# A change to a kernel

A Trainium2 kernel in Tile. Each change is traced through the code before it is run; then its result is given, and at the end why.

## The inputs

From the reference program:

~~~python
D_MODEL = 1024
BATCH = 1
SEQ = 2048
DEPTH = 1
HEAD_DIM = 64
BLOCK = 128
SWA_Q_HEADS = 8
SWA_KV_HEADS = 2
SWA_GROUP = SWA_Q_HEADS // SWA_KV_HEADS
WINDOW = 128
SWA_WIDTH = SWA_Q_HEADS * HEAD_DIM
KV_WIDTH = SWA_KV_HEADS * HEAD_DIM
LRU_WIDTH = D_MODEL // 4
LRU_BLOCKS = 8
LRU_BLOCK_W = LRU_WIDTH // LRU_BLOCKS
CONV_WIDTH = 4
LRU_C = 8.0
FOX_HEADS = 4
FOX_WIDTH = FOX_HEADS * HEAD_DIM
D_MIX = SWA_WIDTH + LRU_WIDTH + FOX_WIDTH
OFF_KA = SWA_WIDTH
OFF_VA = OFF_KA + KV_WIDTH
OFF_XB = OFF_VA + KV_WIDTH
OFF_GB = OFF_XB + LRU_WIDTH
OFF_QC = OFF_GB + LRU_WIDTH
OFF_KC = OFF_QC + FOX_WIDTH
OFF_VC = OFF_KC + FOX_WIDTH
OFF_FC = OFF_VC + FOX_WIDTH
IN_COLS = OFF_FC + FOX_HEADS
IN_SPLITS = (OFF_KA, OFF_VA, OFF_XB, OFF_GB, OFF_QC, OFF_KC, OFF_VC, OFF_FC)
N_GROUPS = 4
EXPERTS_PER_GROUP = 4
N_EXPERTS = N_GROUPS * EXPERTS_PER_GROUP
TOP_K = 2
D_EXPERT = 256
EPS = 1e-6
F32 = jnp.float32
kernel_name = 'hymba_style_hybrid_swa_rglru_fox_hmoe_adaln'
~~~

The reference program's inputs, by name, type and shape:

~~~text
x: float32 [1, 2048, 1024]
c: float32 [1, 1024]
w_mod: float32 [1, 1024, 6144]
b_mod: float32 [1, 6144]
norm_mix: float32 [1, 1024]
norm_ffn: float32 [1, 1024]
w_in: float32 [1, 1024, 2052]
w_out: float32 [1, 1024, 1024]
out_gain: float32 [1, 1024]
sinks: float32 [1, 8]
conv_w: float32 [1, 4, 256]
conv_b: float32 [1, 256]
lru_wa: float32 [1, 8, 32, 32]
lru_ba: float32 [1, 256]
lru_wx: float32 [1, 8, 32, 32]
lru_bx: float32 [1, 256]
lru_lam: float32 [1, 256]
fox_bf: float32 [1, 4]
w_router_group: float32 [1, 1024, 4]
b_router_group: float32 [1, 4]
w_router_expert: float32 [1, 1024, 16]
b_router_expert: float32 [1, 16]
w_gate: float32 [1, 16, 1024, 256]
w_up: float32 [1, 16, 1024, 256]
w_down: float32 [1, 16, 256, 1024]
norm_final: float32 [1024]
~~~

## The kernel

This version passes the check below. Parts that the changes do not touch are left out, as marked.

~~~python
import numpy as np
from contextlib import ExitStack
import concourse.bass as bass
import concourse.bacc as _bacc
import concourse.tile as _tile
from concourse import mybir as _mybir
from concourse._compat import with_exitstack
from concourse.bass_utils import run_bass_kernel_spmd as _run
F32 = _mybir.dt.float32
F32R = _mybir.dt.float32r
BF16 = _mybir.dt.bfloat16
I32 = _mybir.dt.int32
AF = _mybir.ActivationFunctionType
ALU = _mybir.AluOpType
AX = _mybir.AxisListType
PSUM = bass.MemoryType.PSUM
DRAM = bass.MemoryType.DRAM
D = 1024
S = 2048
NT = S // 128
NC = S // 512
KD = D // 128
NV = 6 * 64 + 4
NE = 16
NG = 4
NL = NE + NG
EPS = 1e-6
NEG = -1.0e30
def bview(ap, parts=128):
    return bass.AP(tensor=ap.tensor, offset=ap.offset, ap=[[0, parts]] + [list(a) for a in ap.ap][1:])
@with_exitstack
def tile_kernel(ctx, tc, A, out, dbg=None):
    nc = tc.nc
    dbg = dbg or {}
    pers = ctx.enter_context(tc.tile_pool(name="pers", bufs=1))
    dram = ctx.enter_context(tc.tile_pool(name="dram", bufs=1, space=DRAM))
    ps = ctx.enter_context(tc.tile_pool(name="ps", bufs=2, space=PSUM))
    V, G, ACT, PE, SP = nc.vector, nc.gpsimd, nc.scalar, nc.tensor, nc.sync
    def f32(ap):
        return ap.bitcast(F32)
    def mm(o, l, r, first, last):
        PE.matmul(o, l, r, start=first, stop=last)
    qa_d = dram.tile([2, 512, S], F32, name="qa_d")
    ka_d = dram.tile([2, 128, S], F32, name="ka_d")
    qc_d = dram.tile([2, 256, S], F32, name="qc_d")
    kc_d = dram.tile([2, 256, S], F32, name="kc_d")
    v_d = dram.tile([S, 768], F32, name="v_d")
    cum_d = dram.tile([4, S], F32, name="cum_d")
    y_d = dram.tile([8, 128, S], F32, name="y_d")
    mod_d = dram.tile([4, D], F32, name="mod_d")
    x1_d = dram.tile([S + 256, D], F32, name="x1_d")
    h2_d = dram.tile([S + 128, D], F32, name="h2_d")
    list_d = dram.tile([NL * S, 2], I32, name="list_d")
    jmp = pers.tile([128, 128], F32, name="jmp")
    G.iota(jmp, pattern=[[1, 128]], base=0, channel_multiplier=-1, allow_small_or_imprecise_dtypes=True)
    ident = pers.tile([128, 128], F32, name="ident")
    V.tensor_scalar(ident, jmp, 0.0, None, op0=ALU.is_equal)
    ones = pers.tile([128, 128], F32, name="ones")
    V.memset(ones, 1.0)
    rp = ctx.enter_context(tc.tile_pool(name="rp", bufs=1, reuse_waits="tile"))
    def rt(i, dt, *shape):
        return rp.tile([128] + list(shape), dt, name=f"R{i}", tag=f"R{i}")
    def bank(tag):
        return ps.tile([128, 512], F32, name=tag, tag=tag, bufs={"sc": 3, "tp": 3, "pv": 2}[tag])
    def rsqrt(pool, v, r, n, tag):
        t = pool.tile([128, n], I32, name=tag + "_t", tag=tag + "_t")
        V.tensor_scalar(t, v.bitcast(I32), 1, None, op0=ALU.logical_shift_right)
        V.tensor_scalar(r.bitcast(I32), t, -1.0, 1597463007.0, op0=ALU.mult, op1=ALU.add)
        u = pool.tile([128, n], F32, name=tag + "_u", tag=tag + "_u")
        for _ in range(3):
            V.tensor_tensor(u, r, r, op=ALU.mult)
            V.scalar_tensor_tensor(u, u, -0.5, v, op0=ALU.mult, op1=ALU.mult)
            V.scalar_tensor_tensor(r, u, 1.5, r, op0=ALU.add, op1=ALU.mult)
    def softplus_neg(pool, z, o, n, tag):
        a = pool.tile([128, n], F32, name=tag + "_a", tag=tag + "_a")
        b = pool.tile([128, n], F32, name=tag + "_b", tag=tag + "_b")
        s2 = pool.tile([128, n], F32, name=tag + "_s2", tag=tag + "_s2")
# ... lines 78 to 89 left out
    def split(hi, lo, src, lo_eng=None):
        return (ACT.activation(hi, src, AF.Copy),
                (lo_eng or V).tensor_tensor(lo, src, f32(hi), op=ALU.subtract))
    H = S // 2
    with ExitStack() as p1:
        wk = p1.enter_context(tc.tile_pool(name="wk1", bufs=2, reuse_waits="tile"))
        hp = p1.enter_context(tc.tile_pool(name="hT", bufs=1, reuse_waits="tile"))
        hT = [[[rt(c * 8 + x * 4 + i, F32R, 2, 512) for i in range(4)] for x in range(2)] for c in range(2)]
        def hhi(c, k, sl=slice(None)):
            return hT[c][0][k // 2][:, k % 2, sl]
        def hlo(c, k, sl=slice(None)):
            return hT[c][1][k // 2][:, k % 2, sl]
        wnum = [0]
        AB = hp.tile([128, 16], F32, name="AB")
        halo = hp.tile([128, 2, 3], F32, name="halo")
        hlast = hp.tile([128, 2], F32, name="hlast")
        clast = hp.tile([32, 1], F32, name="clast")
        wg = hp.tile([128, 2, 2, 128], F32, name="wg")
        sp4 = hp.tile([128, 2], F32, name="sp4")
        sp8 = hp.tile([128, 2], F32, name="sp8")
        ca = hp.tile([128, KD], F32, name="ca")
        cT = hp.tile([128, KD], F32, name="cT")
        gm = hp.tile([128, KD], F32, name="gm")
        convp = hp.tile([128, 2, 5], F32, name="convp")
        lrub = hp.tile([128, 2, 3], F32, name="lrub")
        bf = hp.tile([128, 4], F32, name="bf")
# ... lines 116 to 121 left out
        def w_load(i, q=SP):
            w = wk.tile([128, KD, 128], F32, name="wraw")
            q.dma_start(w, A["w_inT"][i])
            return w
        def w_split(w, lo_eng=None):
            o = 16 + wnum[0] % 4 * 2
            wnum[0] += 1
            hi, lo = rt(o, F32R, KD, 128), rt(o + 1, F32R, KD, 128)
            split(hi, lo, w, lo_eng)
            return hi, lo
        xq = {}
        def x_load(hf, c, pool=wk, q=SP):
            xq[hf, c] = []
            for t in range(4):
                x = pool.tile([128, D], F32, name="x", bufs=4)
                r0 = hf * H + c * 512 + t * 128
                q.dma_start(x, A["x"][r0:r0 + 128, :])
                xq[hf, c].append(x)
        def x_norm(hf, c):
            ssq = wk.tile([128, 4], F32, name="ssq")
            rs = wk.tile([128, 4], F32, name="rs")
            for t, x in enumerate(xq[hf, c]):
                sq = wk.tile([128, D], BF16, name="sq", bufs=1)
                ACT.activation(sq, x, AF.Square, accum_out=ssq[:, t:t + 1])
            V.tensor_scalar(ssq, ssq, 1.0 / D, EPS, op0=ALU.mult, op1=ALU.add)
            rsqrt(wk, ssq, rs, 4, "rq")
            for t, x in enumerate(xq[hf, c]):
                G.tensor_scalar(x, x, rs[:, t:t + 1], 1.0, op0=ALU.mult, op1=ALU.mult)
        def x_k(hf, c, k, lo_eng=None):
            p = bank("tp")
            for t, x in enumerate(xq[hf, c]):
                PE.transpose(p[:, t * 128:(t + 1) * 128], x[:, k * 128:(k + 1) * 128], ident)
            h = wk.tile([128, 512], F32, name="hraw")
            if hf or c:
                V.tensor_scalar(h, p, AB[:, 8 + k:9 + k], AB[:, k:k + 1], op0=ALU.mult, op1=ALU.add)
            else:
                ACT.activation(h, p, AF.Identity, scale=AB[:, 8 + k:9 + k], bias=AB[:, k:k + 1])
            split(hhi(c, k), hlo(c, k), h, lo_eng or (G if k % 2 else V))
        ACT.activation(ca, cT, AF.Silu)
        wt = []
        lp = p1.enter_context(tc.tile_pool(name="lru", bufs=2, reuse_waits="tile"))
        x01 = ExitStack()
        xp = x01.enter_context(tc.tile_pool(name="x01", bufs=1, reuse_waits="tile"))
        with tc.tile_pool(name="mod", bufs=1, reuse_waits="tile") as mp:
            bm = mp.tile([128, 16], F32, name="bm")
# ... lines 167 to 171 left out
            for q in range(4):
                ac = mp.tile([128, 2, 256], F32, name="ac", bufs=2)
                for k in range(KD):
                    w = mp.tile([128, 2, 256], F32, name="wm", bufs=5)
# ... lines 176 to 192 left out
            sp = mp.tile([128, 2], F32, name="sp")
# ... lines 194 to 200 left out
        def proj(wh, wl, c):
            p = bank("sc")
            for k in range(KD):
                mm(p, wh[:, k, :], hhi(c, k), k == 0, False)
                mm(p, wh[:, k, :], hlo(c, k), False, False)
                mm(p, wl[:, k, :], hhi(c, k), False, k == KD - 1)
            return p
        lt = {}
        def xb_evac(c, h, p):
            b = lp.tile([128, 515], F32, name="xb", bufs=4)
            lt["xb", c, h] = b
            V.tensor_copy(b[:, 0:3], halo[:, h, :])
            ACT.activation(b[:, 3:515], p, AF.Copy)
            V.tensor_copy(halo[:, h, :], b[:, 512:515])
        def gb_evac(c, h, p):
            b = lp.tile([128, 512], F32, name="gb", bufs=4)
            lt["gb", c, h] = b
            ACT.activation(b, p, AF.Gelu_apprx_tanh)
        def lru_a(c, h):
            xb = lt["xb", c, h]
            xc = lp.tile([128, 512], F32, name="xc")
            lt["xc", c, h] = xc
            V.tensor_scalar(xc, xb[:, 0:512], convp[:, h, 0:1], convp[:, h, 4:5], op0=ALU.mult, op1=ALU.add)
            for k in range(1, 4):
                V.scalar_tensor_tensor(xc, xb[:, k:k + 512], convp[:, h, k:k + 1], xc, op0=ALU.mult, op1=ALU.add)
        def lru_b(c, h):
            ra = lp.tile([128, 512], F32, name="ra")
            lt["ra", c, h] = ra
            for g, dst in ((0, ra), (1, lt["xb", c, h][:, 0:512])):
                p = bank("pv")
                mm(p, wg[:, h, g, :], lt["xc", c, h], True, True)
                ACT.activation(dst, p, AF.Sigmoid, bias=lrub[:, h, g:g + 1])
        def lru_c(hf, c):
            tts = [lp.tile([128, 512], F32, name="tt") for h in range(2)]
            for h in range(2):
                ACT.activation(tts[h], lt["ra", c, h], AF.Tanh, scale=sp4[:, h:h + 1])
                ACT.activation(lt["ra", c, h], lt["ra", c, h], AF.Exp, scale=sp8[:, h:h + 1])
            for h in range(2):
                ACT.activation(tts[h], tts[h], AF.Sqrt, scale=-1.0)
            for h in range(2):
                tt, ra, xc, gb = tts[h], lt["ra", c, h], lt["xc", c, h], lt["gb", c, h]
                V.tensor_tensor(xc, xc, lt["xb", c, h][:, 0:512], op=ALU.mult)
                V.scalar_tensor_tensor(tt, ra, 1.0, tt, op0=ALU.add, op1=ALU.mult)
                V.tensor_tensor(xc, xc, tt, op=ALU.mult)
# ... lines 245 to 249 left out
        def mod_sec(sec):
            ac = wk.tile([128, D], F32, name="ac", bufs=1)
            G.memset(ac, 0.0)
            G.dma_start(ac[0:1, :], A["b_mod"][:, sec * D:(sec + 1) * D])
            for k in range(KD):
                w = wk.tile([128, D], F32, name="x", bufs=4)
                SP.dma_start(w, A["w_mod"][k * 128:(k + 1) * 128, sec * D:(sec + 1) * D])
                V.scalar_tensor_tensor(ac, w, ca[:, k:k + 1], ac, op0=ALU.mult, op1=ALU.add)
            return ac
        def mod_out(sec, ac):
            for n in range(2):
                sl = slice(n * 512, (n + 1) * 512)
                p = bank("pv")
                mm(p[0:32, :], ones[:, 0:32], ac[:, sl], True, True)
                r = wk.tile([1, 512], F32, name="hraw")
                ACT.activation(r, p[0:1, :], AF.Copy)
                if sec == 4:
                    g2 = wk.tile([1, 512], F32, name="hraw")
                    G.dma_start(g2, A["norm_ffn"][:, sl])
                    V.scalar_tensor_tensor(r, r, 1.0, g2, op0=ALU.add, op1=ALU.mult)
                G.dma_start(mod_d[sec - 2:sec - 1, sl], r)
        jobs = [(ka_d, 0, 1.0, 8)] + [(qa_d, i, 0.125, 9 + i) for i in range(4)] + \
               [(kc_d, 0, 1.0, 4), (kc_d, 1, 1.0, 5), (qc_d, 0, 0.125, 6), (qc_d, 1, 0.125, 7)]
        NJ = len(jobs)
        def wv_k(k):
            wv = vp.tile([128, NV], F32, name="wv", bufs=2)
            SP.dma_start(wv, A["w_vf"][k * 128:(k + 1) * 128, :])
            split(wvh[:, k, :], wvl[:, k, :], wv)
        for hf in range(2):
# ... lines 279 to 302 left out
            if hf == 0:
                x01.close()
                vp = p1.enter_context(tc.tile_pool(name="vf", bufs=1, reuse_waits="tile"))
                wvh = vp.tile([128, KD, NV], F32R, name="wvh")
                wvl = vp.tile([128, KD, NV], F32R, name="wvl")
            acs = {}
            for j, (dst, ct, scl, _) in enumerate(jobs):
# ... lines 310 to 314 left out
                for c in range(2):
                    p = proj(wh, wl, c)
                    hi = wk.tile([128, 512], F32R, name="ehi")
                    lo = wk.tile([128, 512], F32R, name="elo")
# ... lines 319 to 339 left out
            fz = vp.tile([128, 8, 4], F32, name="fz")
            if hf == 0:
                wt = []
            for t in range(8):
# ... lines 344 to 351 left out
                v = vp.tile([128, 6, 2, 64], F32R, name="v", bufs=2)
# ... lines 353 to 366 left out
            lf = vp.tile([128, 8, 32], F32, name="lf")
            V.memset(lf, 0.0)
            lz = vp.tile([128, 32], F32, name="lz")
            softplus_neg(vp, fz.rearrange("p t h -> p (t h)"), lz, 32, "spf")
            V.tensor_copy(lf[:, :, 0:4], lz.rearrange("p (t h) -> p t h", h=4))
            zz = vp.tile([32, 4, 128], F32, name="zz")
            V.memset(zz, 1.0)
            V.memset(zz[:, :, 0:1], 0.0)
            for c in range(2):
# ... lines 376 to 378 left out
                ls = wk.tile([32, 512], F32, name="ehi")
                V.tensor_tensor_scan(ls, zz.rearrange("p t k -> p (t k)"), p[0:32, :], 0.0, op0=ALU.mult, op1=ALU.add)
                l3 = ls.rearrange("p (t k) -> p t k", k=128)
                of = vp.tile([32, 5], F32, name="of")
# ... lines 383 to 385 left out
                cs = wk.tile([32, 4, 128], F32, name="elo")
# ... lines 387 to 389 left out
    with ExitStack() as p2:
        wa = p2.enter_context(tc.tile_pool(name="wk2a", bufs=1, reuse_waits="tile"))
        wk = p2.enter_context(tc.tile_pool(name="wk2", bufs=2, reuse_waits="tile"))
        wc = p2.enter_context(tc.tile_pool(name="wk2c", bufs=1, reuse_waits="tile"))
        cmask = wk.tile([128, 128], F32, name="cmask", bufs=1)
        V.tensor_scalar(cmask, jmp, 0.0, NEG, op0=ALU.is_gt, op1=ALU.mult)
        sink = wk.tile([128, 8], F32, name="sink", bufs=1)
        G.dma_start(sink, bview(A["sinks"]))
        SK = [[rt(i * 2 + x, F32R, 2, 384) for x in range(2)] for i in range(2)]
        SV = [rt(4 + i, F32R, 3, 256) for i in range(2)]
        bias = [rt(6 + i, F32, 4, 256) for i in range(2)]
        SQ = [[rt(8 + i * 2 + kv, F32R, 4, 256) for kv in range(2)] for i in range(2)]
        SY = [rt(12 + i, F32, 4, 256) for i in range(2)]
        ST = [rt(14 + i, F32, 4, 256) for i in range(2)] + [wa.tile([128, 4, 256], F32, name="st2")]
        HD = [[rt(16 + 2 * i + x, F32R, 1024) for x in range(2)] for i in range(4)] + \
             [[wa.tile([128, 1024], F32R, name=f"hd{x}") for x in range(2)]]
        ROW = [[p.tile([128, n], F32, name=f"row{i}_{r}") for r in range(4)] for i, p, n in ((0, wa, 1536), (1, wc, 2048))]
# ... lines 407 to 414 left out
        def pv_acc(pv, v, p, n0, first, last):
            npv[0] += 1
            if npv[0] % WHOLE == 0:
                w = wk.tile([128, 512], F32R, name="ptlo", bufs=3)
                ACT.activation(f32(w[:, n0:]), p[:, n0:], AF.Copy)
                PE.matmul(pv[:, n0:], f32(v), f32(w[:, n0:]), start=first, stop=last, skip_group_check=True)
                return
            hi = wk.tile([128, 512], F32R, name="pthi", bufs=3)
            lo = wk.tile([128, 512], F32R, name="ptlo", bufs=3)
            split(hi[:, n0:], lo[:, n0:], p[:, n0:])
            PE.matmul(pv[:, n0:], v, hi[:, n0:], start=first, stop=False, skip_group_check=True)
            PE.matmul(pv[:, n0:], v, lo[:, n0:], start=False, stop=last, skip_group_check=True)
        def swa_load(b):
            kt, vt, qt = SK[b % 2], SV[b % 2], SQ[b % 2]
            t0 = b * 256
            o = 0 if b else 128
            for x in range(2):
                for r in (0, 64):
                    SP.dma_start(f32(kt[x][r:r + 64, :, o:]),
                                 ka_d[x][:, t0 - 128 + o:t0 + 256].rearrange("(v c) t -> c v t", c=64))
                for kv in range(2):
                    SP.dma_start(f32(qt[kv][x * 64:x * 64 + 64]),
                                 qa_d[x][kv * 256:kv * 256 + 256, t0:t0 + 256].rearrange("(h c) t -> c h t", c=64))
            SP.dma_start(f32(vt[:, o // 128:, :]), v_d[t0 - 128 + o:t0 + 256, 0:256].rearrange("(t p) c -> p t c", p=128))
        def swa_unit(n, kv):
# ... lines 440 to 443 left out
            mx = wk.tile([128, 4], F32, name="mx", bufs=4)
            rs = wk.tile([128, 4], F32, name="rsum", bufs=4)
            es = wk.tile([128, 4], F32, name="es", bufs=4)
# ... lines 447 to 473 left out
            tmp = wk.tile([128, 2, 128], F32, name="ytmp")
# ... lines 475 to 481 left out
        def swa_step(weight=None):
            if weight is not None:
                swa_next[1] += weight * 32.0 / SWA_SPAN
            while swa_next[0] < 32 and (weight is None or swa_next[0] < swa_next[1]):
                u = swa_next[0]
                swa_next[0] += 1
                if u % 4 == 0 and u < 28:
                    swa_load(u // 4 + 1)
                swa_unit(u // 2, u % 2)
        def fox_load(h, c, i):
            q = wk.tile([128, 512], F32R, name="fq")
# ... lines 493 to 502 left out
            SP.dma_start(b, bview(cum_d[h:h + 1, sl]))
            return q, kh, kl, v, b
        def fox_row(hb, i):
            c, r = i // 4, i % 4
            q = hb[c][0][:, r * 128:(r + 1) * 128]
            row = ROW[c % 2][r]
            bd = wk.tile([128, 128], F32, name="bd")
            mx = wk.tile([128, 2], F32, name="fmx", bufs=4)
# ... lines 511 to 530 left out
            rs = wk.tile([128, 1], F32, name="frs", bufs=4)
# ... lines 532 to 534 left out
            swa_step(0.5 * (i + 1) / 4)
            return row
        def fox_out(h, c, hb, rows):
            pv = bank("pv")
# ... lines 539 to 547 left out
            tmp = wk.tile([128, 512], F32, name="ftmp", bufs=1)
            yo = wk.tile([128, 512], F32, name="fyo", bufs=1)
            r = (h % 2) * 64
            q = 64 - r
            ACT.activation(tmp[r:r + 64], pv[q:q + 64], AF.Copy)
            V.tensor_tensor(yo[r:r + 64], pv[r:r + 64], tmp[r:r + 64], op=ALU.add)
            SP.dma_start(y_d[6 + h // 2][r:r + 64, c * 512:(c + 1) * 512], yo[r:r + 64])
        SWA_SPAN = 112.0
        WHOLE = 3
        gate_m = wa.tile([128, D], F32, name="gate_m")
        og = wk.tile([128, 8], F32, name="og", bufs=1)
        SP.dma_start(gate_m, bview(mod_d[0:1, :]))
        SP.dma_start(og, A["out_gainT"])
        def wo_prep(k):
            raw = wa.tile([128, D], F32, name="woraw", bufs=2)
            SP.dma_start(raw, A["w_out"][k * 128:(k + 1) * 128, :])
            V.scalar_tensor_tensor(raw, raw, og[:, k:k + 1], gate_m, op0=ALU.mult, op1=ALU.mult)
            wo.append((rt(2 * k, F32R, D), rt(2 * k + 1, F32R, D)))
            split(*wo[k], raw, G)
        wo = []
        li = wa.tile([128, NL, 16, 2], I32, name="woraw", bufs=2)
        V.memset(li, 0)
        G.iota(li[:, 0:NE, :, 0], pattern=[[0, NE], [0, 16]], base=S, channel_multiplier=1)
        G.iota(li[:, NE:NL, :, 0], pattern=[[0, NG], [0, 16]], base=S + 128, channel_multiplier=1)
        zt = wa.tile([128, D], F32, name="woraw", bufs=2)
        V.memset(zt, 0.0)
        def init_lists():
            for e in range(NL):
                SP.dma_start(list_d[e * S:(e + 1) * S, :].rearrange("(p j) w -> p (j w)", p=128),
                             li[:, e].rearrange("p j w -> p (j w)"))
            SP.dma_start(h2_d[S:S + 128, :], zt)
            SP.dma_start(x1_d[S:S + 128, :], zt)
            SP.dma_start(x1_d[S + 128:S + 256, :], zt)
# ... lines 581 to 583 left out
        before = None
# ... lines 585 to 606 left out
    WR = [rt(16 + i, F32, 1024) for i in range(6)]
    def w_fetch(e):
        for k in range(KD):
            w = WR[k // 2].rearrange("p (k g c) -> p k g c", k=2, g=2)
            SP.dma_start(w[:, k % 2, 0, :], A["w_gate"][e, k * 128:(k + 1) * 128, :])
            SP.dma_start(w[:, k % 2, 1, :], A["w_up"][e, k * 128:(k + 1) * 128, :])
        for k in range(2):
            SP.dma_start(WR[4 + k], A["w_down"][e, k * 128:(k + 1) * 128, :])
    def w_splits(W):
        for k in range(KD):
            w = WR[k // 2].rearrange("p (k c) -> p k c", k=2)
            r = split(W[0][k // 2][:, k % 2, :], W[1][k // 2][:, k % 2, :], w[:, k % 2, :], G if k % 2 else V)
        g = r[1]
        for k in range(2):
            r = split(W[2][k], W[3][k], WR[4 + k])
        return r + (g,)
    with ExitStack() as p3:
        cn = p3.enter_context(tc.tile_pool(name="p3c", bufs=1, reuse_waits="tile"))
        wk = p3.enter_context(tc.tile_pool(name="p3w", bufs=2, reuse_waits="tile"))
# ... lines 626 to 628 left out
        wr = cn.tile([128, KD, 20], F32, name="wr")
        SP.dma_start(wr, A["w_rtT"])
        br = cn.tile([128, 20], F32, name="br")
        SP.dma_start(br, bview(A["b_rt"]))
        io4 = cn.tile([128, 4], F32, name="io4")
        G.iota(io4, pattern=[[1, 4]], base=-4, channel_multiplier=0, allow_small_or_imprecise_dtypes=True)
        io16 = cn.tile([128, 16], F32, name="io16")
        G.iota(io16, pattern=[[1, 16]], base=-16, channel_multiplier=0, allow_small_or_imprecise_dtypes=True)
        MM = [cn.tile([128, 4, 3, NL], F32, name=f"MM{i}") for i in range(2)]
# ... lines 638 to 640 left out
        ebase = cn.tile([128, NL], F32, name="ebase")
        G.iota(ebase, pattern=[[S, NL]], base=0, channel_multiplier=0, allow_small_or_imprecise_dtypes=True)
        vals = cn.tile([128, NT, 3, 2], I32, name="vals")
        V.memset(vals, 0)
        G.iota(vals[:, :, :, 0], pattern=[[128, NT], [0, 3]], base=0, channel_multiplier=1)
        before = cn.tile([128, 128], F32, name="before")
        V.tensor_scalar(before, jmp, 0.0, None, op0=ALU.is_gt)
        cumM = cn.tile([128, NL], F32, name="cumM")
        V.memset(cumM, 0.0)
        inv = cn.tile([128, 3], F32, name="inv")
        V.memset(inv[:, 0:1], 1.0 / 512)
        V.memset(inv[:, 1:3], 1.0 / 256)
        GRP = ((0, 4), (4, 6), (6, 8))
        CH = (3, 3, 3, 3, 2, 1, 1)
# ... lines 655 to 657 left out
        def stats(t0, n):
            pst = bank("tp")
            for i in range(n):
                t = t0 + i
                r0 = t * 128
                yt = wk.tile([128, 8, 128], F32, name="yr", bufs=3)
                SP.dma_start(yt, y_d[:, :, r0:r0 + 128].rearrange("c p t -> p c t"))
                yh = wk.tile([128, 8, 128], F32R, name="yh", bufs=4)
                yl = wk.tile([128, 8, 128], F32R, name="yl", bufs=4)
                yhl[t] = yh, yl
                split(yh, yl, yt, G)
                sq = wk.tile([128, 8, 128], F32, name="sq3", bufs=1)
                ACT.activation(sq, yt, AF.Square)
                sg = wk.tile([128, 4, 128], F32, name="sg", bufs=1)
# ... lines 672 to 676 left out
            v3 = wk.tile([128, n, 3], F32, name=f"v3_{n}")
# ... lines 678 to 680 left out
            r3 = wk.tile([128, n * 3], F32, name=f"r3_{n}")
# ... lines 682 to 684 left out
        def out_proj(t):
            r0 = t * 128
            x = wk.tile([128, D], F32, name="x3")
            SP.dma_start(x, A["x"][r0:r0 + 128, :])
            x1 = wk.tile([128, D], F32, name="x1", bufs=5)
# ... lines 690 to 703 left out
        def router(t0, n):
            def small(m, name):
                return wk.tile([128, 4, m], F32, name=name, tag="r_" + name)[:, 0:n, :]
            def bc(ap, m):
                return ap.to_broadcast([128, n, m])
            ss = small(1, "ss").rearrange("p t o -> p (t o)")
            rs = small(1, "rs").rearrange("p t o -> p (t o)")
            for i in range(n):
                junk = wk.tile([128, D], F32, name="sq3", bufs=1)
# ... lines 713 to 716 left out
            for i in range(n):
                r0 = (t0 + i) * 128
                h2 = wk.tile([128, D], F32, name="h2")
# ... lines 720 to 722 left out
                hT = wk.tile([128, KD, 128], F32, name="hT3")
# ... lines 724 to 730 left out
            def first_max(p, m, io, oh, w):
                c, j = small(w, "fc"), small(1, "fj")
                V.tensor_tensor(c, p, bc(m, w), op=ALU.is_ge)
                V.tensor_tensor(c, c, bc(io.unsqueeze(1), w), op=ALU.mult)
                V.tensor_reduce(j, c, axis=AX.X, op=ALU.min)
                V.tensor_tensor(oh, bc(io.unsqueeze(1), w), bc(j, w), op=ALU.is_equal)
            lg = small(20, "lg")
            V.tensor_tensor(lg, pl[:, 0:n * 20].rearrange("p (t e) -> p t e", e=20), bc(br.unsqueeze(1), 20), op=ALU.add)
            M = MM[len(batches) % 2][:, 0:n]
            batches.append(t0)
            m = small(3, "m")
            ohg = M[:, :, 2, 16:20]
            V.tensor_reduce(m[:, :, 0:1], lg[:, :, 0:4], axis=AX.X, op=ALU.max)
            first_max(lg[:, :, 0:4], m[:, :, 0:1], io4, ohg, 4)
            pen = small(4, "pen")
            V.tensor_scalar(pen, ohg, -NEG, NEG, op0=ALU.mult, op1=ALU.add)
            em, em2 = small(16, "em"), small(16, "em2")
            V.tensor_tensor(em.rearrange("p t (g l) -> p t g l", g=4), lg[:, :, 4:20].rearrange("p t (g l) -> p t g l", g=4),
                            pen.unsqueeze(3).to_broadcast([128, n, 4, 4]), op=ALU.add)
            V.tensor_reduce(m[:, :, 1:2], em, axis=AX.X, op=ALU.max)
            first_max(em, m[:, :, 1:2], io16, M[:, :, 0, 0:16], 16)
            V.scalar_tensor_tensor(em2, M[:, :, 0, 0:16], NEG, em, op0=ALU.mult, op1=ALU.add)
            V.tensor_reduce(m[:, :, 2:3], em2, axis=AX.X, op=ALU.max)
            first_max(em2, m[:, :, 2:3], io16, M[:, :, 1, 0:16], 16)
            Ms, cp = small(NL, "Ms"), small(NL, "cp")
            V.tensor_reduce(Ms, M.rearrange("p t s e -> p t e s"), axis=AX.X, op=ALU.add)
            V.tensor_copy(cp[:, 0, :], cumM)
            for i in range(1, n):
                V.tensor_tensor(cp[:, i, :], cp[:, i - 1, :], Ms[:, i - 1, :], op=ALU.add)
            V.tensor_tensor(cumM, cp[:, n - 1, :], Ms[:, n - 1, :], op=ALU.add)
            pr = bank("pv")
            mm(pr[:, 0:n * NL], before, Ms.rearrange("p t e -> p (t e)"), True, False)
            mm(pr[:, 0:n * NL], ones, cp.rearrange("p t e -> p (t e)"), False, True)
            pr = pr[:, 0:n * NL].rearrange("p (t e) -> p t e", e=NL)
            fl, row = small(NL, "fl"), small(NL, "row")
            V.tensor_scalar(fl, pr, -63.5, 1.0 / 128, op0=ALU.add, op1=ALU.mult)
            V.scalar_tensor_tensor(row, pr, 16.0, bc(ebase.unsqueeze(1), NL), op0=ALU.mult, op1=ALU.add)
            V.tensor_scalar(fl, fl, 12582912.0, None, op0=ALU.add)
            V.tensor_scalar(fl, fl, -12582912.0, -2047.0, op0=ALU.add, op1=ALU.mult)
            V.tensor_tensor(row, row, fl, op=ALU.add)
            jk = wk.tile([128, 4, 3, NL], F32, name="jk")[:, 0:n]
            V.tensor_tensor(jk, M, row.unsqueeze(2).to_broadcast([128, n, 3, NL]), op=ALU.mult)
            df = small(3, "df")
            V.tensor_reduce(df, jk, axis=AX.X, op=ALU.add)
            di = wk.tile([128, 4, 3], I32, name="di")[:, 0:n]
            V.tensor_copy(di, df)
            ex, sm, pp, sw = small(21, "ex"), small(2, "sm"), small(2, "pp"), small(1, "sw")
            V.tensor_tensor(ex[:, :, 0:4], lg[:, :, 0:4], bc(m[:, :, 0:1], 4), op=ALU.subtract)
            V.tensor_tensor(ex[:, :, 4:20], em, bc(m[:, :, 1:2], 16), op=ALU.subtract)
            V.tensor_tensor(ex[:, :, 20:21], m[:, :, 2:3], m[:, :, 1:2], op=ALU.subtract)
            ACT.activation(ex, ex, AF.Exp)
            V.tensor_reduce(sm[:, :, 0:1], ex[:, :, 0:4], axis=AX.X, op=ALU.add)
            V.tensor_reduce(sm[:, :, 1:2], ex[:, :, 4:20], axis=AX.X, op=ALU.add)
            V.reciprocal(sm, sm)
            V.tensor_copy(pp[:, :, 0:1], sm[:, :, 1:2])
            V.tensor_tensor(pp[:, :, 1:2], ex[:, :, 20:21], sm[:, :, 1:2], op=ALU.mult)
            V.tensor_tensor(sw, pp[:, :, 0:1], pp[:, :, 1:2], op=ALU.add)
            V.reciprocal(sw, sw)
            V.tensor_tensor(sw, sw, sm[:, :, 0:1], op=ALU.mult)
            V.tensor_tensor(vals[:, t0:t0 + n, 0:2, 1].bitcast(F32), pp, bc(sw, 2), op=ALU.mult)
            for i in range(n):
                for s in range(3):
                    d = G.indirect_dma_start(out=list_d[:, :],
                                             out_offset=bass.IndirectOffsetOnAxis(ap=di[:, i, s:s + 1], axis=0),
                                             in_=vals[:, t0 + i, s, :], in_offset=None)
                    tc.declare_no_dep(d.ins, group="places", reason="each place is written once")
                    tc.add_to_no_dep_group("places", d.ins)
                    placed.append(d.ins)
        starts = [sum(CH[:i]) for i in range(len(CH))]
        stats(0, CH[0])
        w_fetch(0)
        for c, n in enumerate(CH):
            for i in range(n):
                out_proj(starts[c] + i)
                if i == 0 and c + 1 < len(CH):
                    stats(starts[c + 1], CH[c + 1])
            router(starts[c], n)
        W0 = [[rt(i * 4 + j, F32R, 2, 512) for j in range(4)] for i in range(2)] + \
             [[rt(8 + i * 2 + j, F32R, D) for j in range(2)] for i in range(2)]
        w_splits(W0)
        pc = bank("pv")
        mm(pc[:, 0:NL], ones, cumM, True, True)
        ci = pers.tile([1, NL], I32, name="ci")
        V.tensor_copy(ci, pc[0:1, 0:NL])
        for e in range(NL):
            nreg.append(nc.values_load(ci[0:1, e:e + 1], min_val=0, max_val=S))
    with ExitStack() as p4:
        wp = p4.enter_context(tc.tile_pool(name="p4w", bufs=2, reuse_waits="tile"))
        wk = p4.enter_context(tc.tile_pool(name="p4k", bufs=1, reuse_waits="tile"))
        yp = p4.enter_context(tc.tile_pool(name="p4y", bufs=2, reuse_waits="tile"))
        xh = [wk.tile([128, KD, 128], F32R, name=f"xh{i}") for i in range(3)]
        xl = [wk.tile([128, KD, 128], F32R, name=f"xl{i}") for i in range(3)]
        xg = [wk.tile([128, D], F32, name=f"xg{i}") for i in range(4)]
        for i in (3, 0, 1, 2):
            V.memset(xg[i], 0.0)
        LT = [wk.tile([128, NT, 2], I32, name=f"LT{i}") for i in range(4)]
        X5 = [wk.tile([128, D], F32, name=f"X5{i}") for i in range(4)]
        LG = [wk.tile([128, NT, 2], I32, name=f"LG{i}") for i in range(2)]
        PI = [wk.tile([128, 1], I32, name=f"PI{i}") for i in range(4)]
        hid = [wk.tile([128, 256], F32, name=f"hid{i}") for i in range(2)]
        hh = [wk.tile([128, 2, 128], F32R, name=f"hh{i}") for i in range(2)]
        hl = [wk.tile([128, 2, 128], F32R, name=f"hl{i}") for i in range(2)]
        W = [W0, [[wk.tile([128, 2, 512], F32R, name=f"w1{i}{j}") for j in range(4)] for i in range(2)] +
             [[rt(12 + i * 2 + j, F32R, D) for j in range(2)] for i in range(2)]]
        gate_f, nf = rt(22, F32, D), rt(23, F32, D)
        last_add = {}
        lists = []
        pend, got, nx = [], [], [0]
        def list_load(dst, e):
            i = SP.dma_start(dst.rearrange("p j w -> p (j w)"), list_d[e * S:(e + 1) * S, :].rearrange("(p j) w -> p (j w)", p=128))
            if len(lists) < 3:
                for d in placed:
                    tc.add_manual_dep(i.ins, d.name, _mybir.DependencyInfo(
                        _mybir.DependencyClass.Sync, _mybir.DependencyReason.DATA), reason="all places written")
            lists.append(e)
        def gather(dst, idx):
            G.indirect_dma_start(out=dst, out_offset=None, in_=h2_d[:, :],
                                 in_offset=bass.IndirectOffsetOnAxis(ap=idx, axis=0), bounds_check=S - 1, oob_is_err=False)
        def x_T(src, i):
            for hf in range(2):
                p = bank("tp")
                for k in range(4):
                    PE.transpose(p[:, k * 128:(k + 1) * 128], src[:, (hf * 4 + k) * 128:(hf * 4 + k + 1) * 128], ident)
                sl = slice(hf * 4, hf * 4 + 4)
                split(xh[i][:, sl, :], xl[i][:, sl, :], p.rearrange("p (k t) -> p k t", k=4))
        def split_h(i):
            p = bank("tp")
            for k in range(2):
                PE.transpose(p[:, k * 128:(k + 1) * 128], hid[i][:, k * 128:(k + 1) * 128], ident)
            return split(hh[i], hl[i], p[:, 0:256].rearrange("p (k t) -> p k t", k=2))
        def down(w, idx, g, i=1, yo=None):
            if yo is None:
                yo = yp.tile([128, D], F32, name="yo", bufs=3)
            for n in range(2):
                sl = slice(n * 512, (n + 1) * 512)
                pd = bank("sc")
                for k in range(2):
                    mm(pd, hh[i][:, k, :], w[2][k][:, sl], k == 0, False)
                    mm(pd, hh[i][:, k, :], w[3][k][:, sl], False, False)
                    mm(pd, hl[i][:, k, :], w[2][k][:, sl], False, k == 1)
                v = V.tensor_tensor(yo[:, sl], pd, gate_f[:, sl], op=ALU.mult)
            a = G.indirect_dma_start(out=x1_d[:, :], out_offset=bass.IndirectOffsetOnAxis(ap=idx, axis=0),
                                     in_=yo, in_offset=None, compute_op=ALU.add)
            if g:
                tc.declare_no_dep(a.ins, group=f"fin{g - 1}", reason="tokens of another group")
            tc.add_to_no_dep_group(f"add{g}", a.ins)
            last_add[g] = a.ins
            return v, a
        def after(ins):
            c = ExitStack()
            for i in ins:
                c.enter_context(tc.issue_after(i.ins))
            return c
        def gates(e, t):
            w, lt, xi = W[e % 2], LT[e % 4], 0 if t == 0 else 2 - t % 2
            pg = bank("pv")
            for k in range(KD):
                wh, wl = w[0][k // 2][:, k % 2, :], w[1][k // 2][:, k % 2, :]
                mm(pg, xh[xi][:, k, :], wh, k == 0, False)
                mm(pg, xh[xi][:, k, :], wl, False, False)
                mm(pg, xl[xi][:, k, :], wh, False, k == KD - 1)
            h = hid[min(t, 1)]
            a = ACT.activation(h, pg[:, 0:256], AF.Silu)
            V.scalar_tensor_tensor(h, h, lt[:, t, 1:2].bitcast(F32), pg[:, 256:512], op0=ALU.mult, op1=ALU.mult)
            return a
        def body(e):
            lt = LT[e % 4]
            if e + 3 < NE:
                list_load(LT[(e + 3) % 4], e + 3)
            if e and e % 4 == 0:
                list_load(LG[(e // 4 - 1) % 2], NE + e // 4 - 1)
            if e == NE - 1:
                list_load(LG[(NG - 1) % 2], NL - 1)
            with tc.If(nreg[e] > 256):
                gather(xg[1], lt[:, 2, 0:1])
            gates(e, 0)
            if e:
                split_h(1)
            x_T(xg[0], 1)
            if e + 1 < NE:
                gather(xg[0], LT[(e + 1) % 4][:, 1, 0:1])
            last = ()
            if e:
                last = down(W[(e - 1) % 2], PI[(e - 1) % 4], (e - 1) // 4)
            last += split_h(0)
            gates(e, 1)
            if e + 1 < NE:
                x_T(xg[3], 0)
                if e + 2 < NE:
                    gather(xg[3], LT[(e + 2) % 4][:, 0, 0:1])
            end = down(W[e % 2], lt[:, 0, 0:1], e // 4, 0)
            if e + 1 < NE:
                tc.keep_in_program_order(V.tensor_copy(PI[e % 4], lt[:, 1, 0:1]))
                w_splits(W[(e + 1) % 2])
                if e + 2 < NE:
                    w_fetch(e + 2)
            if e >= 4:
                g = e // 4 - 1
                now = list(pend)
                pend.clear()
                with after(last):
                    for f in now:
                        fin_calc(*f)
                    if e % 4 and e < NE - 1:
                        for u in range(2 * (e % 4) - 2, 2 * (e % 4)):
                            pend.append(fin_get(g, u))
                if e == NE - 1:
                    end += split_h(1) + down(W[e % 2], lt[:, 1, 0:1], e // 4, yo=WR[2])
                if e == NE - 1:
                    return now
                with after(end):
                    for f in now:
                        fin_put(*f)
                    if e == NE - 2:
                        for u in (4, 5):
                            pend.append(fin_get(g, u, WR[u - 4]))
        def chain(e, t):
            if t < NT:
                lt = LT[e % 4]
                with tc.If(nreg[e] > t * 128):
                    if t + 1 < NT:
                        with tc.If(nreg[e] > (t + 1) * 128):
                            gather(xg[2 - t % 2], lt[:, t + 1, 0:1])
                    if e < NE - 1:
                        split_h(1)
                    x_T(xg[1] if t % 2 == 0 else xg[2], 2 - t % 2)
                    if e < NE - 1:
                        down(W[e % 2], lt[:, t - 1, 0:1], e // 4)
                    gates(e, t)
                    if e < NE - 1:
                        tc.keep_in_program_order(V.tensor_copy(PI[e % 4], lt[:, t, 0:1]))
                    else:
                        split_h(1)
                        down(W[e % 2], lt[:, t, 0:1], e // 4)
                    chain(e, t + 1)
        def fin_get(g, t, x=None):
            if x is None:
                x = X5[nx[0] % 4]
                nx[0] += 1
            i = G.indirect_dma_start(out=x, out_offset=None, in_=x1_d[:, :],
                                     in_offset=bass.IndirectOffsetOnAxis(ap=LG[g % 2][:, t, 0:1], axis=0))
            if g + 1 < NG:
                tc.declare_no_dep(i.ins, group=f"add{g + 1}", reason="tokens of another group")
                tc.add_manual_dep(i.ins, last_add[g].name, _mybir.DependencyInfo(
                    _mybir.DependencyClass.Sync, _mybir.DependencyReason.DATA), reason="the group's last sum")
            tc.add_to_no_dep_group(f"fin{g}", i.ins)
            got.append(i)
            return g, t, x
        def fin_calc(g, t, x):
            ss = yp.tile([128, 1], F32, name="ss5")
            junk = yp.tile([128, D], BF16, name="junk5", bufs=1)
            ACT.activation(junk, x, AF.Square, accum_out=ss)
            V.tensor_scalar(ss, ss, 1.0 / D, EPS, op0=ALU.mult, op1=ALU.add)
            rs = yp.tile([128, 1], F32, name="rs5")
            rsqrt(yp, ss, rs, 1, "rq5")
            V.scalar_tensor_tensor(x, x, rs, nf, op0=ALU.mult, op1=ALU.mult)
        def fin_put(g, t, x):
            i = G.indirect_dma_start(out=out, out_offset=bass.IndirectOffsetOnAxis(ap=LG[g % 2][:, t, 0:1], axis=0),
                                     in_=x, in_offset=None, bounds_check=S - 1, oob_is_err=False)
            tc.declare_no_dep(i.ins, group="out", reason="each token is written once")
            tc.add_to_no_dep_group("out", i.ins)
            return i
        def fin_chain(g, t):
            if t < NT:
                with tc.If(nreg[NE + g] > t * 128):
                    f = fin_get(g, t)
                    fin_calc(*f)
                    fin_put(*f)
                    fin_chain(g, t + 1)
        list_load(LT[0], 0)
        for e in range(1, 3):
            list_load(LT[e], e)
        SP.dma_start(gate_f, bview(mod_d[3:4, :]))
        SP.dma_start(nf, bview(A["norm_final"]))
        gather(xg[3], LT[0][:, 0, 0:1])
        gather(xg[0], LT[0][:, 1, 0:1])
        x_T(xg[3], 0)
        gather(xg[3], LT[1][:, 0, 0:1])
        w_fetch(1)
        for e in range(NE):
            left = body(e)
            chain(e, 2)
            if e > 4 and e % 4 == 3 and e < NE - 1:
                fin_chain(e // 4 - 1, 6)
        fs = [fin_get(NG - 1, u, xg[u]) for u in range(4)]
        with after(got[-1:]):
            for f in left:
                fin_put(*f)
        for f in fs:
            fin_calc(*f)
            fin_put(*f)
        fin_chain(NG - 2, 6)
        fin_chain(NG - 1, 4)
    def dump(name, ap):
        if name in dbg:
            SP.dma_start(dbg[name], ap)
    for nm, t in (("qa", qa_d), ("ka", ka_d), ("qc", qc_d), ("kc", kc_d), ("v", v_d), ("cum", cum_d), ("mod", mod_d)):
        dump(nm, t[tuple(slice(None) for _ in t.shape)])
    dump("yb", y_d[4:6])
    dump("ya", y_d[0:4])
    dump("yc", y_d[6:8])
    dump("h2", h2_d[0:S, :])
def _layout(i):
    i = {k: np.asarray(v) for k, v in i.items()}
    o = {}
    o["x"] = i["x"][0]
    o["cT"] = np.ascontiguousarray(i["c"].reshape(KD, 128).T)
    o["w_mod"] = i["w_mod"][0]
    o["b_mod"] = i["b_mod"]
    o["b_modT"] = np.ascontiguousarray(i["b_mod"][0, 0:2 * D].reshape(16, 128).T)
    o["norm_mixT"] = np.ascontiguousarray(i["norm_mix"].reshape(KD, 128).T)
    o["norm_ffn"] = i["norm_ffn"]
    w = i["w_in"][0]
    offs = [768, 896, 1024, 1152, 1536, 1664, 1280, 1408, 512, 0, 128, 256, 384]
    o["w_inT"] = np.stack([np.ascontiguousarray(w[:, a:a + 128].reshape(KD, 128, 128).transpose(1, 0, 2)) for a in offs])
    wv = np.concatenate([w[:, 640:768], w[:, 1792:2048], w[:, 2048:2052]], axis=1)
    o["w_vf"] = np.ascontiguousarray(wv)
    cv = np.concatenate([i["conv_w"][0], i["conv_b"]], axis=0)
    o["convT"] = np.ascontiguousarray(cv.reshape(5, 2, 128).transpose(2, 1, 0))
    lr = np.stack([i["lru_ba"][0], i["lru_bx"][0], i["lru_lam"][0]])
    o["lruT"] = np.ascontiguousarray(lr.reshape(3, 2, 128).transpose(2, 1, 0))
    o["lru_wa"] = i["lru_wa"][0]
    o["lru_wx"] = i["lru_wx"][0]
    o["fox_bf"] = i["fox_bf"]
    o["sinks"] = i["sinks"]
    o["w_out"] = i["w_out"][0]
    o["out_gainT"] = np.ascontiguousarray(i["out_gain"].reshape(8, 128).T)
    wr = np.concatenate([i["w_router_group"][0], i["w_router_expert"][0]], axis=1)
    o["w_rtT"] = np.ascontiguousarray(wr.reshape(KD, 128, 20).transpose(1, 0, 2))
    o["b_rt"] = np.concatenate([i["b_router_group"], i["b_router_expert"]], axis=1)
    for k in ("w_gate", "w_up", "w_down"):
        o[k] = i[k][0]
    o["norm_final"] = i["norm_final"][None, :]
    return o
def kernel(**inputs):
    arrays = _layout(inputs)
    nc = _bacc.Bacc("TRN2", target_bir_lowering=False, num_devices=1)
    aps = {k: nc.dram_tensor("in_" + k, v.shape, _mybir.dt.from_np(v.dtype), kind="ExternalInput").ap()
           for k, v in arrays.items()}
    out = nc.dram_tensor("out_0_dram", (S, D), F32, kind="ExternalOutput").ap()
    with _tile.TileContext(nc) as tc:
        tile_kernel(tc, aps, out)
    r = _run(nc, [{"in_" + k: v for k, v in arrays.items()}], core_ids=[0])
    return np.asarray(r.results[0]["out_0_dram"]).reshape(1, S, D)
~~~

## The check

Each version is built for the chip and then run in the instruction-level simulator with its race detector on. The run must end, and the outputs must be finite and agree with the reference within bounds. A version can fail by a data race, a semaphore race, a deadlock, NaN or inf, wrong values, a read of memory that it has not written, or a refusal by the build. The simulator fills memory that was never written with NaN and refuses most reads of bytes that still belong to an earlier tile. Tile gives a tile its slot at its first write; tiles of one tag take their slots in the order in which the code first writes them, while other ready work may be reordered; a deadlock over slots is found when the kernel is built.

## Change 1, to the kernel above

~~~diff
--- before.py
+++ after.py
@@ -934,13 +934,13 @@
                     if e % 4 and e < NE - 1:
                         for u in range(2 * (e % 4) - 2, 2 * (e % 4)):
                             pend.append(fin_get(g, u))
+                with after(end):
+                    for f in now[:2]:
+                        fin_put(*f)
                 if e == NE - 1:
-                    end += split_h(1) + down(W[e % 2], lt[:, 1, 0:1], e // 4, yo=WR[2])
-                if e == NE - 1:
-                    return now
-                with after(end):
-                    for f in now:
-                        fin_put(*f)
+                    split_h(1)
+                    down(W[e % 2], lt[:, 1, 0:1], e // 4, yo=WR[2])
+                    return now[2:]
                     if e == NE - 2:
                         for u in (4, 5):
                             pend.append(fin_get(g, u, WR[u - 4]))
~~~

### Trace

1. The diff, in order.
 - The `with after(end)` block moves ahead of the `e == NE - 1` branch. It now puts `now[:2]` and also runs for e = 15. It touches `X5`, `LG`, `out` and the GpSimd queue.
 - In the e = 15 branch, `end +=` is dropped. `split_h(1)` and `down(... yo=WR[2])` stay, and the return becomes `now[2:]`.
 - The unchanged lines `if e == NE - 2: for u in (4, 5): pend.append(fin_get(g, u, WR[u - 4]))` keep 20 columns of indentation, but the header above them is now `if e == NE - 1:`. They touch `WR[0]`, `WR[1]`, `LG[0]`, `x1_d`.

2. Does `now[:2]` lose any unit in the middle bodies? Each of e = 5, 6, 7 appends `range(2*(e%4)-2, 2*(e%4))`, so units 0,1, then 2,3, then 4,5 of group 0. At e = 6, `now` is units 0,1. At e = 7 it is 2,3, and at e = 8 it is 4,5 of group 0. Since e % 4 = 0 there, nothing is appended, so e = 9 has an empty `now`. Its length never exceeds two, and `now[:2]` is complete for e = 4 to 12.

3. Group 2 by hand.
 - e = 13: g = 13//4 - 1 = 2, and units 0,1 are fetched.
 - e = 14: `now` is units 0,1, calculated and put, while units 2,3 are fetched into `X5`.
 - Before the change, e = 14 went on to fetch units 4,5 into `WR[0]` and `WR[1]`, giving `pend` four entries.

4. Is that fetch still reached at e = 14? The test `e == NE - 2` sits inside the body of `if e == NE - 1:`, directly after `return now[2:]`. At e = 14 the outer test is false. At e = 15 the return leaves first. The fetch is dead code for every e.

5. The last body, e = 15. `now` is units 2,3 only. `fin_calc` runs on both and `fin_put` stores both. The guard `e < NE - 1` blocks any further append. `now[2:]` is empty, so `left` is empty and `for f in left: fin_put(*f)` does nothing.

6. Does other code cover units 4,5 of group 2?
 - In the expert loop, `fin_chain(e // 4 - 1, 6)` runs at e = 7 and 11, for groups 0 and 1, starting at unit 6.
 - After the loop comes `fin_chain(NG - 2, 6)`, which is group 2 starting at unit 6.
 - `fs` covers group 3 units 0 to 3, and `fin_chain(NG - 1, 4)` is group 3 too.
 Nothing visits group 2 units 4 and 5.

7. What do those units hold? The router places rank r at 16*r - 2047*(r//128), which equals 16*(r%128) + r//128. `list_load` reads with `(p j)`, so column j holds ranks 128j to 128j+127. Units 4,5 are ranks 512 to 767. Groups average 2048/4 = 512 tokens. If group 2 has 512 or fewer, both columns are padding with indices at or above S, which `fin_put` drops by `bounds_check=S - 1`, and nothing is lost. With more than 512, each token of rank 512 to 767 has no row in `out`. Each token has one group (`ohg`), so no other group's put covers it. The count depends on input data that is not printed. The fetch that can no longer be reached read these units into `WR[0]` and `WR[1]`, although a conditional chain from unit 4 would have skipped padding, so a populated unit 4 is plausible.

8. Do the moved puts create an ordering hazard at e = 15? `end` comes from `down(..., 0)` and holds a Vector and a GpSimd instruction, and `issue_after` adds NoSync edges from later instructions to these earlier ones. No cycle forms. The put reads `x` after `fin_calc` wrote it, a tracked dependency. It writes `out`, while the following `down` adds into `x1_d`, a different tensor. `split_h(1)` still precedes the last `down`, so `hh[1]` and `hl[1]` are written before their matmuls.

9. `WR[2]` as `yo`: `w_splits` for expert 15 read it at e = 14, and the slot dependency orders the new write. `WR[0]` and `WR[1]` merely lose their users. `with after(got[-1:])` wraps an empty loop, and `got` is nonempty. No new operand or space appears. The left-out parts of the router and `out_proj` do not touch this bookkeeping.

10. Weighing. Ordering, slots and legality all close. The one fault is the unreachable fetch of group 2 units 4,5, which leaves `out` rows unwritten whenever group 2 holds more than 512 tokens. Unwritten memory is filled with NaN, so the output should carry NaN rows; were the buffer zeroed instead, the values would be wrong. The forecast is NaN in the output, with some chance that group 2 is small enough to hide the loss.

Verdict before the run: it produces NaN or inf (chance of passing: 22 in 100).

### Result

The version produced NaN or inf.

~~~text
output 0 (1, 2048, 1024): relative error nan (under 2e-2 is asked for); farthest at (0, 1586, 0): nan for -0.250161349773407; 197632 of 2097152 elements are not finite
~~~

## Trying a fix

Steps 4, 6 and 7 found this fault. The 197632 non-finite elements are 193 rows of 1024, one of them row 1586, which fits 705 tokens in group 2. The repair must make the `WR` fetch reachable at e = 14, inside `with after(end)`, where it stood.

~~~diff
--- before.py
+++ after.py
@@ -938,11 +938,11 @@
                     for f in now[:2]:
                         fin_put(*f)
+                    if e == NE - 2:
+                        for u in (4, 5):
+                            pend.append(fin_get(g, u, WR[u - 4]))
                 if e == NE - 1:
                     split_h(1)
                     down(W[e % 2], lt[:, 1, 0:1], e // 4, yo=WR[2])
                     return now[2:]
-                    if e == NE - 2:
-                        for u in (4, 5):
-                            pend.append(fin_get(g, u, WR[u - 4]))
         def chain(e, t):
             if t < NT:
~~~

At e = 14 `pend` again receives units 4 and 5, after `w_splits` has read `WR[0]` and `WR[1]`. At e = 15 all four units are calculated; `now[:2]` stores units 2 and 3, and `now[2:]` reaches `left`. No buffer is added. The remaining risk is the earlier stores at e = 15 beside the last `down`, but they touch different tensors, so a pass is likely. Chance of passing: 93 in 100.

The patched version passed the check.

The patched version passed, so the fetch of units 4 and 5 at e = 14 and their stores through `left` hold in the simulator; it was not run on a chip. The patch cures the fault and gives up nothing of the change: the earlier puts of `now[:2]`, the shorter `end` and `return now[2:]` all stay. No run tested these parts one by one.

## Why change 1 failed

The deciding rule is Python's control flow, read from the code: lines after a `return` in the same block never run, so no `e` reaches the fetch. Before the change, `if e == NE - 2:` stood inside `with after(end):`, a block that e = 14 entered because only e = 15 had returned. A chip would be harmed too: the rows of `out` that no put covers would keep whatever the memory held before.

The trace in hindsight. The forecast was right. Step 4 decided it, with steps 5 and 6 showing that `left` is empty and that no chain for group 2 starts below unit 6. Step 7 left open whether group 2 exceeds 512 tokens, since that rests on unprinted input data; the result settles it. Step 10's doubt whether unwritten `out` would read as NaN or as zeros is settled as NaN. Steps 8 and 9 found no ordering fault in the moved puts and in `yo=WR[2]`; the patched version keeps both and passed the check. Step 9 names the wrong kind of dependency, though its conclusion holds: `WR[2]` is the same tile that `w_splits` read, so no new slot is taken, and Tile orders the new write by the write-after-read dependency on that tile. `WR[0]` and `WR[1]` also keep their users in `w_fetch` and `w_splits`; they lose only the fetch, calculation and put of units 4 and 5.

To carry over. When a diff moves or replaces a block header above unchanged lines, read which `if` and which `return` those lines now fall under, then count that every unit of each group is still fetched and put once.
